# A change to a kernel

A Trainium2 kernel in Tile. Each change is traced through the code before it is run; then its result is given, and at the end why.

## The inputs

From the reference program:

~~~python
D_MODEL = 1024
BATCH = 1
SEQ = 512
DEPTH = 2
D_MIX = D_MODEL
M_WIDTH = D_MIX // 2
M_HEADDIM = 64
M_HEADS = M_WIDTH // M_HEADDIM
M_GROUPS = 2
M_HPG = M_HEADS // M_GROUPS
M_STATE = 128
M_CONV = 4
M_CHUNK = 128
M_CONV_DIM = M_WIDTH + 2 * M_GROUPS * M_STATE
M_PROJ = M_WIDTH + M_CONV_DIM + M_HEADS
S_WIDTH = D_MIX // 4
S_GROUP_CH = 16
S_GROUPS = S_WIDTH // S_GROUP_CH
S_STATE = 64
R_WIDTH = D_MIX - M_WIDTH - S_WIDTH
R_HEADDIM = 64
R_HEADS = R_WIDTH // R_HEADDIM
R_DECAY_LORA = 32
R_AAA_LORA = 32
R_GATE_LORA = 64
R_PROJ = 3 * R_WIDTH + R_DECAY_LORA + R_AAA_LORA + R_GATE_LORA
D_IN = M_PROJ + S_WIDTH + R_PROJ
D_FF = 2816
NORM_EPS = 1e-5
RWKV_GN_EPS = 64e-5
MACARON_WEIGHT = 0.5
kernel_name = 'hybrid_ssd_s5_rwkv7_macaron'
_first_inputs = setup_inputs
_narrow_inputs = setup_inputs
~~~

The reference program's inputs, by name, type and shape:

~~~text
x: float32 [1, 512, 1024]
ffn1_norm: float32 [2, 1024]
ffn1_wg: float32 [2, 1024, 2816]
ffn1_wu: float32 [2, 1024, 2816]
ffn1_wd: float32 [2, 2816, 1024]
mix_norm: float32 [2, 1024]
w_in: float32 [2, 1024, 2696]
w_out: float32 [2, 1024, 1024]
m_A_log: float32 [2, 8]
m_dt_bias: float32 [2, 8]
m_conv_w: float32 [2, 1024, 4]
m_conv_b: float32 [2, 1024]
m_D: float32 [2, 8]
m_norm_w: float32 [2, 512]
s_A_re: float32 [2, 16, 64]
s_A_im: float32 [2, 16, 64]
s_B_re: float32 [2, 16, 64, 16]
s_B_im: float32 [2, 16, 64, 16]
s_C_re: float32 [2, 16, 16, 64]
s_C_im: float32 [2, 16, 16, 64]
s_log_dt: float32 [2, 16]
s_D: float32 [2, 256]
s_glu_w: float32 [2, 256, 256]
s_glu_b: float32 [2, 256]
r_mu: float32 [2, 896]
r_w0: float32 [2, 256]
r_w2: float32 [2, 32, 256]
r_a0: float32 [2, 256]
r_a2: float32 [2, 32, 256]
r_g2: float32 [2, 64, 256]
r_k_k: float32 [2, 256]
r_k_a: float32 [2, 256]
r_r_k: float32 [2, 4, 64]
r_gn_w: float32 [2, 256]
r_gn_b: float32 [2, 256]
ffn2_norm: float32 [2, 1024]
ffn2_wg: float32 [2, 1024, 2816]
ffn2_wu: float32 [2, 1024, 2816]
ffn2_wd: float32 [2, 2816, 1024]
final_norm: float32 [1024]
~~~

## The kernel

This version passes the check below. Parts that the changes do not touch are left out, as marked.

~~~python
from contextlib import ExitStack
import numpy as np
import concourse.bass as bass
import concourse.tile as tile
from concourse import mybir
F32 = mybir.dt.float32
F32R = mybir.dt.float32r
I32 = mybir.dt.int32
AF = mybir.ActivationFunctionType
ALU = mybir.AluOpType
ADD, SUB, MUL, MAX, MIN = ALU.add, ALU.subtract, ALU.mult, ALU.max, ALU.min
PSUM = bass.MemoryType.PSUM
DRAM = bass.MemoryType.DRAM
L = 512
D = 1024
KD = D // 128
FF = 2816
KF = FF // 128
PARTS = ((0, 4), (4, 4), (8, 4), (12, 4), (16, 3), (19, 3))
EPS = 1e-5
EM = 0.6065306597126334
TAGS = {
    "x": (1024, 4), "hh": (512, 8), "hl": (512, 8),
    "raw": (1024, 3), "whi": (1024, 3), "wlo": (1024, 3),
    "rstd": (512, 1), "gain": (32, 2),
    "up": (515, 2), "tm": (512, 1), "kk": (512, 1), "sq": (512, 1), "y": (512, 1), "w": (512, 1),
    "sg": (512, 1), "g": (1024, 1), "p": (1056, 3), "kr": (512, 1), "bon": (1024, 1), "yf": (1024, 1),
    "bk": (2048, 1), "qr": (2048, 1), "bh": (2048, 1), "QG": (2048, 1), "ES": (2048, 1),
    "b0": (1024, 1), "b1": (1024, 1), "b2": (1024, 1), "b3": (1024, 1), "b4": (1024, 1), "b5": (1024, 1),
    "b6": (1024, 1),
}
RATIO = {"s5": 2.0, "tail": 1.0}
W = 6.0
RATES = [1.5] * 6 + [1.0] * 7
ENDS = "P0 L7 P1 L7 Q0 Q1 O0 O1"
STREAM = "C00 C01 C02 C03 K00 Z00 K01 C10 K02 C11 K03 Z01 C12 C13 Z10 K10 Z11"
SLACK = 5.0
PASSES = (4, 2), (6, 2), (0, 4)
LAG = 1
GATES = (14, 21), (10, 18), (10, 18)
BEHIND = mybir.DependencyInfo(mybir.DependencyClass.NoSync, mybir.DependencyReason.DATA)
BANKS = {"mm": 3, "mr": 2, "mc": 1, "ms": 2}
CB = {}
PB = {}
def constants():
    p = np.arange(128)[:, None]
    f = np.arange(128)[None, :]
    t32 = np.arange(32)[None, :]
    p32 = p % 32
    parts = [
        ("ident", p == f),
        ("tri", p <= f),
        ("low", p > f),
        ("ones", np.ones((128, 128))),
        ("blk64", (p // 64) == (f // 64)),
        ("mqr", np.concatenate([p32 < t32, p32 <= t32], 1)),
        ("eye32", p32 == t32),
        ("eye64", (p % 64) == np.arange(64)[None, :]),
    ]
    for s in (2, 4, 8, 16, 1):
        m = (p32 // (2 * s) == t32 // (2 * s)) & (p32 % (2 * s) < s) & (t32 % (2 * s) >= s)
        parts.append((f"e{s}", m))
    parts.append(("sel", (p < 16) & ((p % 8) == np.arange(8)[None, :])))
    parts.append(("eye16", (p < 16) & (p == np.arange(16)[None, :])))
    parts.append(("heads", (p // 64) == np.arange(2)[None, :]))
    sgn = np.where(p < 64, 1.0, -1.0)
    parts.append(("sgn", sgn))
    parts.append(("nsgn", -sgn))
    o = 0
    for n, a in parts:
        CB[n] = (o, a.shape[1])
        o += a.shape[1]
    return np.concatenate([np.asarray(a, np.float32) for _, a in parts], 1)
def pack(parts, where):
    o = 0
    for n, a in parts:
        where[n] = (o, a.shape[1])
        o += a.shape[1]
    return np.concatenate([a for _, a in parts], 1)
def layout(z):
    n = z["w_in"].shape[0]
    col = lambda v: v.reshape(-1, 128).T
    rep = lambda v: np.tile(v.reshape(1, -1), (128, 1))
    dup = lambda a: np.concatenate([a, a], 0)
    cat = lambda a, b: np.concatenate([a, b], 0)
    gains, par, s5p, s5b = [], [], [], []
    for i in range(n):
        gains.append(pack([
            ("n1", col(z["ffn1_norm"][i])),
            ("nm", col(z["mix_norm"][i])),
            ("n2", col(z["ffn2_norm"][i])),
            ("fn", col(z["final_norm"])),
        ], PB))
        par.append(pack([
            ("cw", z["m_conv_w"][i].reshape(8, 128, 4).transpose(1, 0, 2).reshape(128, 32)),
            ("cb", col(z["m_conv_b"][i])),
            ("D", col(np.repeat(z["m_D"][i], 64))),
            ("nw", col(z["m_norm_w"][i])),
# ... lines 99 to 119 left out
    def tiles(w):
        k, m = w.shape[1:]
        return w.reshape(n, k // 128, 128, m // 128, 128).transpose(0, 3, 2, 1, 4)
    zz, xbc, dt, s, r = np.split(z["w_in"], [512, 1536, 1544, 1800], axis=2)
    t = lambda a, j: a[:, :, 128 * j:128 * j + 128]
    w_in = np.concatenate([s, t(r, 6), t(r, 2), t(r, 0), t(r, 4), t(r, 3), t(r, 1), t(r, 5)]
                          + [q for g in range(2) for q in (xbc[:, :, 256 * g:256 * g + 256], t(xbc, 4 + g),
                                                           t(xbc, 6 + g), zz[:, :, 256 * g:256 * g + 256])], 2)
    out = {
# ... lines 129 to 131 left out
        "w_in": tiles(w_in), "w_out": tiles(z["w_out"]),
        "w_dt": dt.reshape(n, KD, 128, 8).transpose(0, 2, 1, 3),
    }
    for f in ("ffn1", "ffn2"):
# ... lines 136 to 138 left out
class Kernel:
    def __init__(self, tc, a, out):
        self.tc, self.nc, self.a, self.out = tc, tc.nc, a, out
        self.pin = None
        self.ahead, self.gates, self.subs = [], [], []
    def t(self, tag, shape, dt=F32):
        n, bufs = TAGS[tag]
        v = self.sb.tile([128, n], dt, tag=tag, name=tag, bufs=bufs)
        f = 1
        for s in shape[1:]:
            f *= s
        assert f <= n, (tag, shape)
        v = v[0:shape[0], 0:f]
        if len(shape) == 3:
            v = v.rearrange("p (a b) -> p a b", b=shape[2])
        elif len(shape) == 4:
            v = v.rearrange("p (a b c) -> p a b c", b=shape[2], c=shape[3])
        return v
    def x_tiles(self):
        return [q for _ in range(KD // 2) for q in (lambda x: (x[:, 0], x[:, 1]))(self.t("x", [128, 2, L]))]
    def small(self, name, shape, dt=F32):
        return self.sb.tile(list(shape), dt, tag=name, name=name, bufs=1)
    def bank(self, tag, *shape):
        v = self.ps.tile([128, 512], F32, tag=tag, name=tag, bufs=BANKS[tag])
        if not shape:
            return v
        f = 1
        for s in shape:
            f *= s
        v = v[:, 0:f]
        if len(shape) == 2:
            return v.rearrange("p (a b) -> p a b", b=shape[1])
        if len(shape) == 3:
            return v.rearrange("p (a b c) -> p a b c", b=shape[1], c=shape[2])
        return v
    def k(self, n):
        o, w = CB[n]
        return self.cst[:, o:o + w]
    def p(self, n, j=None):
        o, w = PB[n]
        return self.P[:, o:o + w] if j is None else self.P[:, o + j:o + j + 1]
    def gn(self, n, j):
        o = PB[n][0]
        return self.gains[:, o + j:o + j + 1]
    def fetch_w(self, src, k, m, cut):
        raw = self.t("raw", [128, k, m])
        for q in cut:
            self.nc.sync.dma_start(out=raw[:, q], in_=src[:, q])
        return raw
    def load_w(self, src, k, m):
# ... lines 189 to 196 left out
        for q in cut:
            nc.scalar.activation(out=hi[:, q], in_=raw[:, q], func=AF.Copy)
            sub = nc.vector.tensor_tensor(out=lo[:, q], in0=raw[:, q], in1=hi[:, q].bitcast(F32), op=SUB)
            self.behind(sub, self.subs.pop(0) if self.subs else None)
        return hi, lo
    def behind(self, ins, name):
        if name is not None:
            self.tc.add_manual_dep(ins.ins, name, BEHIND, reason="issue order")
    def gemm(self, ps, w, act, ks=None):
        nc = self.nc
        hi, lo = w
        last = len(act) - 1
        for k in ks or range(len(act)):
            ah, al = act[k]
            first = nc.tensor.matmul(out=ps, lhsT=hi[:, k], rhs=ah, start=(k == 0), stop=False)
            self.behind(first, self.gates.pop(0) if self.gates else self.pin)
            nc.tensor.matmul(out=ps, lhsT=hi[:, k], rhs=al, start=False, stop=False)
            nc.tensor.matmul(out=ps, lhsT=lo[:, k], rhs=ah, start=False, stop=(k == last))
    def split(self, src, hi, lo):
        self.nc.scalar.activation(out=hi, in_=src, func=AF.Copy)
        self.nc.vector.tensor_tensor(out=lo, in0=src, in1=hi.bitcast(F32), op=SUB)
    def split_h(self, src):
        hh, hl = self.t("hh", [128, L], F32R), self.t("hl", [128, L], F32R)
        v = lambda a: a if len(src.shape) == 2 else a.rearrange("p (c t) -> p c t", t=src.shape[2])
        self.split(src, v(hh), v(hl))
        return hh, hl
    def rsqrt(self, v, y, a):
        V = self.nc.vector
        V.tensor_scalar(out=y.bitcast(I32), in0=v.bitcast(I32), scalar1=-0.5, scalar2=1597463007.0, op0=MUL, op1=ADD)
        for _ in range(3):
            V.scalar_tensor_tensor(out=a, in0=y, scalar=-0.5, in1=y, op0=MUL, op1=MUL)
            V.tensor_tensor(out=a, in0=a, in1=v, op=MUL)
            V.scalar_tensor_tensor(out=y, in0=a, scalar=1.5, in1=y, op0=ADD, op1=MUL)
    def row_sums(self, parts, bank):
        b = self.bank(bank, 4)
        for i in range(4):
            for k, a in enumerate(parts):
                self.nc.tensor.matmul(out=b[:, i:i + 1], lhsT=a[:, 128 * i:128 * i + 128], rhs=self.k("ones")[:, 0:1],
                                      start=(k == 0), stop=(k == len(parts) - 1))
        return b
    def token_rstd(self, b, n, tag):
        v, y, a = (self.small(f"rr{tag}{q}", [128, 4]) for q in "vya")
        self.nc.vector.tensor_scalar(out=v, in0=b, scalar1=1.0 / n, scalar2=EPS, op0=MUL, op1=ADD)
        self.rsqrt(v, y, a)
        return y
    def row_rstd(self, b, n, out, dg, bank):
        nc = self.nc
        y = self.token_rstd(b, n, bank)
        dg = dg.rearrange("p (i t) -> p i t", i=4)
        last = nc.vector.tensor_tensor(out=dg, in0=self.k("ident").unsqueeze(1).to_broadcast([128, 4, 128]),
                                       in1=y.unsqueeze(2).to_broadcast([128, 4, 128]), op=MUL)
        b = self.bank(bank)
        nc.tensor.matmul(out=b, lhsT=self.k("ones"), rhs=dg, start=True, stop=True)
        nc.scalar.activation(out=out, in_=b, func=AF.Copy)
        return last
    def sum_squares(self, xs):
        nc = self.nc
        acc = None
        for k, x in enumerate(xs):
            sq = self.t("up", [128, L])
            nc.scalar.activation(out=sq, in_=x, func=AF.Square)
            if acc is not None:
                a2 = self.t("y" if k % 2 else "w", [128, L])
                nc.gpsimd.tensor_tensor(out=a2, in0=acc, in1=sq, op=ADD)
                sq = a2
            acc = sq
        return acc
    def norm(self, gain, gates):
        nc = self.nc
        act = []
        for k in range(KD):
            hi, lo = self.t("hh", [128, L], F32R), self.t("hl", [128, L], F32R)
            g = self.gn(gain, k)
            nc.scalar.activation(out=hi, in_=self.x[k], func=AF.Copy, scale=g)
            nc.vector.scalar_tensor_tensor(out=lo, in0=self.x[k], scalar=g, in1=hi.bitcast(F32), op0=MUL, op1=SUB)
            act.append((hi, lo))
# ... lines 273 to 275 left out
        self.gates = [None] * gates[0] + [self.last(mybir.EngineType.PE)]
        dg = self.row_rstd(b, D, rstd, self.t("tm", [128, L]), "mr")
        self.gates += [None] * (gates[1] - len(self.gates)) + [self.last(mybir.EngineType.PE)]
        self.subs = [None] * 3 + [dg.ins.name] * 2
        return act, rstd
    def ffn(self, gain, f, i):
# ... lines 282 to 286 left out
        for k0, nk in PARTS:
            gs = []
            for j in range(k0, k0 + nk):
# ... lines 290 to 300 left out
                g = (g[:, 0:L], g[:, L:2 * L])
                self.split(u, *g)
                gs.append(g)
            for m in range(KD):
# ... lines 305 to 308 left out
    def mix(self, i):
# ... lines 310 to 312 left out
        xd = self.dp.tile([KD, 128, L], F32, tag="xd", name="xd")
# ... lines 314 to 323 left out
        def proj(j, post):
            w = self.load_w(w_in[j], KD, 128)
            ps = self.bank("mm")
            for k in range(KD):
                self.gemm(ps, w, act, [k])
                yield 0.64
            post(ps)
        def project(k0, nk, m):
            if k0 == PASSES[0][0] and m % 2 == 0:
                x = self.t("x", [128, 2, L])
                for j in range(2):
                    xs.append(x[:, j])
                    nc.sync.dma_start(out=x[:, j], in_=xd[m + j])
            w = self.load_w(w_out[m, :, k0:k0 + nk], nk, 128)
            ps = self.bank("mm")
            for q in range(nk):
                self.gemm(ps, w, ys[k0:k0 + nk], [q])
                yield 0.64
            nc.vector.tensor_tensor(out=xs[m], in0=ps, in1=xs[m], op=ADD)
        conv = lambda g, j: proj(9 + 6 * g + j, lambda ps: self.ssd_conv(ps, g, j))
        gate = lambda g, j: proj(13 + 6 * g + j, lambda ps: self.ssd_z(ps, g, j))
        def stream():
# ... lines 346 to 350 left out
            for ct in range(2):
                yield from proj(3 + 3 * ct, lambda ps: self.rwkv_k(ps, ct))
                yield from proj(4 + 3 * ct, lambda ps: self.rwkv_r(ps, ct))
                yield from proj(5 + 3 * ct, lambda ps: self.rwkv_v(ps, ct))
            ps = self.bank("ms")
            wd = self.small("wdt", [128, KD, 8])
            wd2 = self.small("wdt2", [128, KD, 2, 8], F32R)
            nc.sync.dma_start(out=wd, in_=self.a["w_dt"][i])
            nc.scalar.activation(out=wd2[:, :, 0], in_=wd, func=AF.Copy)
            nc.vector.tensor_tensor(out=wd2[:, :, 1], in0=wd, in1=wd2[:, :, 0].bitcast(F32), op=SUB)
            for k, (ah, al) in enumerate(act):
                nc.tensor.matmul(out=ps[0:16], lhsT=wd2[:, k], rhs=ah, start=(k == 0), stop=False)
                nc.tensor.matmul(out=ps[0:16], lhsT=wd2[:, k], rhs=al, start=False, stop=(k == KD - 1))
# ... lines 364 to 405 left out
        def passes(n):
            for k0, nk in n:
                if k0 + nk == KD:
                    ys[6:8] = [self.split_h(self.bon[:, ct]) for ct in range(2)]
                for m in range(KD):
                    yield from project(k0, nk, m)
        def tail():
            for c in range(4):
                if f"K1{c}" not in STREAM:
                    yield from self.ssd_chunk(1, c)
# ... lines 416 to 424 left out
    def last(self, engine):
        return next(q for q in reversed(self.nc.cur_bb.bb.instructions) if q.engine == engine).name
    def last_pe(self):
        return self.last(mybir.EngineType.PE)
    def rwkv_pre(self):
        nc = self.nc
        self.mu1 = self.small("mu1", [128, 7])
        nc.vector.tensor_scalar(out=self.mu1, in0=self.p("mu"), scalar1=-1.0, scalar2=1.0, op0=MUL, op1=ADD)
        self.wa = self.small("wa", [128, 4])
        o = PB["w0"][0]
        assert PB["a0"][0] == o + 2
        nc.vector.tensor_scalar(out=self.wa, in0=self.P[:, o:o + 4], scalar1=0.5, scalar2=None, op0=MUL)
        self.ka1 = self.small("ka1", [128, 2])
        nc.vector.tensor_scalar(out=self.ka1, in0=self.p("ka"), scalar1=-1.0, scalar2=1.0, op0=MUL, op1=ADD)
    def shifted(self, ps, j, out):
        nc = self.nc
        up = self.t("up", [128, L + 1])
        tm = self.t("tm", [128, L])
        nc.gpsimd.memset(up[:, 0:1], 0.0)
        nc.vector.tensor_tensor(out=up[:, 1:], in0=ps, in1=self.rstd, op=MUL)
        nc.scalar.activation(out=tm, in_=up[:, 1:], func=AF.Copy, scale=self.mu1[:, j:j + 1])
        nc.vector.scalar_tensor_tensor(out=out, in0=up[:, 0:L], scalar=self.p("mu", j), in1=tm, op0=MUL, op1=ADD)
    def sigmoid(self, t):
        self.nc.gpsimd.tensor_scalar(out=t, in0=t, scalar1=0.5, scalar2=0.5, op0=MUL, op1=ADD)
    def rwkv_l(self, ps):
# ... lines 450 to 459 left out
        self.rg = self.t("g", [128, 2, L])
        self.LC = self.small("LC", [128, 2, 16])
        rst = self.t("kk", [128, 16, 32])
        nc.gpsimd.memset(rst, 1.0)
        nc.gpsimd.memset(rst[:, :, 0:1], 0.0)
        rst = rst.rearrange("p c t -> p (c t)")
        sgs = []
        for ct in range(2):
# ... lines 468 to 478 left out
            nc.tensor.matmul(out=b, lhsT=w[64:128], rhs=Lt[64:128], start=True, stop=True)
            nc.scalar.activation(out=self.rg[:, ct], in_=b, func=AF.Copy)
            nc.vector.tensor_tensor_scan(out=sg, data0=rst, data1=sg, initial=0.0, op0=MUL, op1=ADD)
            nc.gpsimd.memset(self.Lam[:, ct, :, 0:1], 1.0)
            sgs.append(sg)
        for ct, sg in enumerate(sgs):
            nc.scalar.activation(out=self.Lam[:, ct, :, 1:33], in_=sg.rearrange("p (c t) -> p c t", t=32),
                                 func=AF.Exp, scale=-EM)
            nc.scalar.activation(out=self.iL[:, ct], in_=sg, func=AF.Exp, scale=EM)
        nc.gpsimd.tensor_copy(out=self.LC, in_=self.Lam[:, :, :, 32])
    def rwkv_k(self, ps, ct):
        nc = self.nc
# ... lines 491 to 499 left out
        kk, sq, w = (self.t(n, [128, L]) for n in ("kk", "sq", "w"))
        nc.scalar.activation(out=kk, in_=k, func=AF.Copy, scale=self.p("kk", ct))
        nc.scalar.activation(out=sq, in_=kk, func=AF.Square)
        b = self.bank("mr", 4, 2)
        for i in range(4):
            nc.tensor.matmul(out=b[:, i], lhsT=sq[:, 128 * i:128 * i + 128], rhs=self.k("heads"), start=True, stop=True)
        v, n, a1 = (self.small("kn" + q, [128, 4, 2]) for q in "vna")
        nc.vector.tensor_scalar(out=v, in0=b, scalar1=1e-24, scalar2=None, op0=MAX)
        self.rsqrt(v, n, a1)
        y = self.t("y", [128, 4, 2, 64])
        nc.vector.tensor_copy(out=y, in_=n.unsqueeze(3).to_broadcast([128, 4, 2, 64]))
        y, b = y.rearrange("p i h d -> p i (h d)"), self.bank("mr", 4, 128)
        for i in range(4):
# ... lines 513 to 517 left out
        nc.vector.tensor_tensor(out=v32(qr[:, 0]), in0=v32(kk), in1=Lam[:, :, 0:32], op=MUL)
        nc.gpsimd.tensor_tensor(out=kk, in0=kk, in1=a, op=MUL)
        nc.vector.tensor_tensor(out=bk[:, 0], in0=kk, in1=iL, op=MUL)
        nc.vector.tensor_tensor(out=bk[:, 1], in0=k, in1=iL, op=MUL)
        for q in range(2):
            nc.gpsimd.tensor_tensor(out=v32(bh[:, q]), in0=v32(bk[:, q]),
                                    in1=self.LC[:, ct].unsqueeze(2).to_broadcast([128, 16, 32]), op=MUL)
    def rwkv_r(self, ps, ct):
        nc = self.nc
        v32 = lambda a: a.rearrange("p (c t) -> p c t", t=32)
        if ct == 0:
            self.bon = self.t("bon", [128, 2, L])
        x = self.t("kk", [128, L])
        self.shifted(ps, ct, x)
        nc.vector.tensor_tensor(out=v32(self.qr[:, ct, 1]), in0=v32(x), in1=self.Lam[:, ct, :, 1:33], op=MUL)
        nc.vector.scalar_tensor_tensor(out=x, in0=x, scalar=self.p("rk", ct), in1=self.rk, op0=MUL, op1=MUL)
        b = self.bank("mr")
        nc.tensor.matmul(out=b, lhsT=self.k("blk64"), rhs=x, start=True, stop=True)
        nc.scalar.activation(out=self.bon[:, ct], in_=b, func=AF.Copy)
    def rwkv_v(self, ps, ct):
        self.shifted(ps, ct + 4, self.rv[:, ct])
        self.nc.gpsimd.tensor_tensor(out=self.bon[:, ct], in0=self.bon[:, ct], in1=self.rv[:, ct], op=MUL)
    def to_tok(self, src, out):
        nc = self.nc
        for n in range(2):
            b = self.bank("mr").rearrange("p (i c d) -> p i c d", i=2, c=2)
            for i in range(2):
                for ct in range(2):
                    o = (2 * n + i) * 128
                    nc.tensor.transpose(b[:, i, ct], src(ct)[:, o:o + 128], self.k("ident"))
            nc.scalar.activation(out=out[:, 2 * n:2 * n + 2], in_=b.rearrange("p i c (h d) -> p i (c h) d", h=2),
                                 func=AF.Copy)
    def rwkv_core(self):
        nc = self.nc
# ... lines 552 to 560 left out
        TT, XE = (self.t("x", [128, 32, 32]).rearrange("p (s j) t -> p s j t", s=2) for _ in range(2))
        MB, MK = (self.t("x", [128, 16, 64]).rearrange("p j (s t) -> p j s t", s=2) for _ in range(2))
        E = self.t("ES", [128, 64, 32]).rearrange("p (s j) t -> p s j t", s=4)
        T, Tt, X, E1 = TT[:, 0], TT[:, 1], XE[:, 0], XE[:, 1]
        eb = lambda n: self.k(n).unsqueeze(1).to_broadcast([128, 8, 32])
        mask = self.k("mqr").rearrange("p (s t) -> p s t", s=2).unsqueeze(1).to_broadcast([128, 4, 2, 32])
        for q, M in ((0, MB), (1, MK)):
            for h in range(2):
# ... lines 569 to 579 left out
                if q == 0:
                    H = half[h]
                    nc.vector.tensor_tensor(out=E1[:, H], in0=MB[:, H, 0], in1=eb("e1"), op=MUL)
                    for n, s in enumerate((2, 4, 8, 16)):
                        nc.gpsimd.tensor_tensor(out=E[:, n, H], in0=MB[:, H, 0], in1=eb(f"e{s}"), op=MUL)
                    nc.vector.tensor_tensor(out=Tt[:, H], in0=eb("eye32"), in1=E1[:, H], op=SUB)
                    nc.vector.transpose(out=f(T[:, H]), in_=f(Tt[:, H]))
                yield 1.6
        def mm(lh, rh):
            b = self.bank("mr", 8, 32)
            for j in range(8):
                for s in blk:
                    nc.tensor.matmul(out=b[s, j], lhsT=lh[s, j], rhs=rh[s, j], start=True, stop=True)
            return b
        QB = self.t("QG", [128, 16, 128]).rearrange("p j (s d) -> p j s d", s=2)
# ... lines 595 to 597 left out
        for n in range(4):
            for H in half:
                px = mm(E[:, n, H], T[:, H])
                nc.scalar.activation(out=X[:, H], in_=px, func=AF.Copy)
                yield 1.1
            if n < 3:
# ... lines 604 to 614 left out
            if n == 1:
                for H in half:
                    pb = self.bank("mr", 8, 64)
                    for j in range(8):
                        for s in blk:
                            nc.tensor.matmul(out=pb[s, j], lhsT=MK[s, H.start + j, 0], rhs=vt[s, H.start + j],
                                             start=True, stop=True)
                    nc.scalar.activation(out=QB[:, H, 1], in_=pb, func=AF.Copy)
                    yield 1.5
        TQ = self.t("bh", [128, 16, 128]).rearrange("p j (s d) -> p j s d", s=2)
        for g in range(4):
# ... lines 626 to 629 left out
            if g % 2:
                nc.scalar.activation(out=TQ[:, 4 * g:4 * g + 4], in_=pb, func=AF.Copy)
            else:
                nc.vector.tensor_copy(out=TQ[:, 4 * g:4 * g + 4], in_=pb)
            yield 1.0
        self.r_tiles = bt, vt, kt, MB, MK, TQ
    def rwkv_ends(self):
# ... lines 637 to 643 left out
        S = self.t("ES", [128, 32, 64]).rearrange("p (c h) d -> p c h d", c=16)
        Y1 = self.t("x", [128, 16, 64])
        for ct in range(2):
            nc.gpsimd.tensor_tensor(out=Pm[:, :, ct], in0=self.k("eye64").unsqueeze(1).to_broadcast([128, 16, 64]),
                                    in1=self.LC[:, ct].unsqueeze(2).to_broadcast([128, 16, 64]), op=MUL)
        nc.gpsimd.memset(S[:, 0], 0.0)
        def PG(h):
            by_b = lambda a, b: a.rearrange("p (i b) h d -> p i b h d", b=4)[:, 2 * h:2 * h + 2, b]
            for bb in ((0, 1), (2, 3)):
# ... lines 653 to 671 left out
                for b in bb:
                    nc.vector.tensor_tensor(out=by_b(Pm, b), in0=pb[b][:, 0], in1=by_b(Pm, b), op=ADD)
                    nc.scalar.activation(out=by_b(Gm, b), in_=pb[b][:, 1], func=AF.Copy)
                yield 1.3
        def YQ(h):
# ... lines 677 to 688 left out
            for j in range(8):
                J = 8 * h + j
# ... lines 691 to 694 left out
                if j == 3:
                    yield 1.5
            nc.scalar.activation(out=Y1[:, 8 * h:8 * h + 8], in_=pb, func=AF.Copy)
            yield 1.5
        def chain():
            nc.gpsimd.tensor_copy(out=S[:, 1], in_=Gm[:, 0])
            for c in range(1, 15):
                if c % 4 == 1:
                    pc = self.bank("mc", 4, 2, 64)
                q = pc[:, (c - 1) % 4]
                for ct in range(2):
                    for o in hd:
                        nc.tensor.matmul(out=q[o, ct], lhsT=Pm[o, c, ct], rhs=S[o, c, ct], start=True, stop=True)
                nc.vector.tensor_tensor(out=S[:, c + 1], in0=q, in1=Gm[:, c], op=ADD)
                yield 0.4
        def out(h):
# ... lines 711 to 717 left out
                                             rhs=S[hd[hp], c, ct], start=True, stop=True)
            y = self.t("y" if h else "kk", [128, 8, 64])
            sq = self.t("w" if h else "sq", [128, 8, 64])
            for hp in range(2):
                pick = lambda a: a.rearrange("p (i h) d -> p i h d", h=2)[:, :, hp]
                nc.vector.tensor_tensor(out=pick(y), in0=bs[hp].rearrange("p i c d -> p (i c) d"),
                                        in1=pick(Y1[:, 8 * h:8 * h + 8]), op=ADD)
            m, v, n, a = (self.small(f"gn{q}{h}", [128, 8]) for q in "mvna")
            wide = lambda a: a.unsqueeze(2).to_broadcast([128, 8, 64])
            nc.vector.tensor_reduce(out=m, in_=y, axis=mybir.AxisListType.X, op=ADD)
            nc.vector.tensor_scalar(out=m, in0=m, scalar1=-1.0 / 64, scalar2=None, op0=MUL)
            nc.vector.tensor_tensor(out=y, in0=y, in1=wide(m), op=ADD)
            nc.scalar.activation(out=sq, in_=y, func=AF.Square)
            nc.vector.tensor_reduce(out=v, in_=sq, axis=mybir.AxisListType.X, op=ADD)
            nc.vector.tensor_scalar(out=v, in0=v, scalar1=1.0 / 64, scalar2=64e-5, op0=MUL, op1=ADD)
            self.rsqrt(v, n, a)
            nc.vector.tensor_tensor(out=y, in0=y, in1=wide(n), op=MUL)
            yield 1.6
            y, b = y.rearrange("p (i c h) d -> p i c (h d)", i=2, c=2), self.bank("mr", 2, 2, 128)
            for ct in range(2):
                for i in range(2):
                    nc.tensor.transpose(b[:, ct, i], y[:, i, ct], self.k("ident"))
            for ct in range(2):
                o, g = (q[:, ct, 256 * h:256 * h + 256] for q in (self.bon, self.rg))
                nc.vector.scalar_tensor_tensor(out=o, in0=b[:, ct].rearrange("p i t -> p (i t)"),
                                               scalar=self.p("gw", ct), in1=o, op0=MUL, op1=ADD)
                nc.vector.scalar_tensor_tensor(out=o, in0=o, scalar=self.p("gb", ct), in1=g, op0=ADD, op1=MUL)
            yield 0.4
        links = chain()
        for q in ENDS.split():
            n = int(q[1:])
            if q[0] == "L":
                for _ in range(n):
                    yield next(links)
            else:
                yield from {"P": PG, "Q": YQ, "O": out}[q[0]](n)
    def ssd_dt(self, ps):
        nc = self.nc
        d16 = self.t("w", [16, L])
        nc.vector.tensor_tensor(out=d16, in0=ps, in1=self.rstd[0:16], op=MUL)
        b = self.bank("ms", 4, 8)
        for c in range(4):
            nc.tensor.matmul(out=b[:, c], lhsT=d16[:, 128 * c:128 * c + 128], rhs=self.k("sel")[0:16],
                             start=True, stop=True)
        s3 = [128, 4, 8]
        x, e, w, dt, dA = (self.small("dt" + n, s3) for n in "xewda")
        V = nc.vector
        V.tensor_tensor(out=x, in0=b, in1=self.p("db").unsqueeze(1).to_broadcast(s3), op=ADD)
        V.tensor_scalar(out=w, in0=x, scalar1=-1.0, scalar2=None, op0=MUL)
        V.tensor_tensor(out=w, in0=x, in1=w, op=MIN)
        nc.scalar.activation(out=e, in_=w, func=AF.Exp)
        V.tensor_scalar(out=w, in0=e, scalar1=2.0, scalar2=None, op0=ADD)
        V.reciprocal(out=w, in_=w)
        V.tensor_tensor(out=e, in0=e, in1=w, op=MUL)
        V.tensor_tensor(out=w, in0=e, in1=e, op=MUL)
        f = lambda a: a.rearrange("p c h -> p (c h)")
        V.tensor_scalar(out=dt, in0=w, scalar1=2.0 / 19, scalar2=None, op0=MUL)
        for n in (17, 15, 13, 11, 9, 7, 5, 3):
            V.scalar_tensor_tensor(out=f(dt), in0=f(dt), scalar=2.0 / n, in1=f(w), op0=ADD, op1=MUL)
        V.scalar_tensor_tensor(out=f(dt), in0=f(dt), scalar=2.0, in1=f(e), op0=ADD, op1=MUL)
        V.scalar_tensor_tensor(out=f(dt), in0=f(x), scalar=0.0, in1=f(dt), op0=MAX, op1=ADD)
        ea = self.small("ea", [128, 8])
        nc.scalar.activation(out=ea, in_=self.p("al"), func=AF.Exp)
        V.scalar_tensor_tensor(out=dA, in0=dt, scalar=-1.0, in1=ea.unsqueeze(1).to_broadcast(s3), op0=MUL, op1=MUL)
        b = self.bank("ms", 3, 32)
        for n, m in enumerate(("tri", "low", "ones")):
            nc.tensor.matmul(out=b[:, n], lhsT=self.k(m), rhs=f(dA), start=True, stop=True)
        ex = self.small("ex", [128, 3, 4, 8])
        nc.scalar.activation(out=ex.rearrange("p n c h -> p n (c h)"), in_=b, func=AF.Exp)
        self.dt, self.dA, self.eA, self.dec, self.cdec = dt, dA, ex[:, 0], ex[:, 1], ex[:, 2]
    def ssd_conv(self, ps, g, j):
        nc = self.nc
        if j == 0:
            self.xs[g] = self.t(f"b{g}", [128, 2, L])
        if j == 2:
            self.BC = self.t("b2", [128, 2, L])
        ch = (2 * g, 2 * g + 1, 4 + g, 6 + g)[j]
        x = self.xs[g][:, j] if j < 2 else self.BC[:, j - 2]
        up = self.t("up", [128, L + 3])
        nc.gpsimd.memset(up[:, 0:3], 0.0)
        nc.vector.tensor_tensor(out=up[:, 3:], in0=ps, in1=self.rstd, op=MUL)
        o = PB["cw"][0] + 4 * ch
        w = [self.P[:, o + q:o + q + 1] for q in range(4)]
        nc.scalar.activation(out=x, in_=up[:, 0:L], func=AF.Identity, scale=w[0], bias=self.p("cb", ch))
        for q in range(1, 4):
            nc.vector.scalar_tensor_tensor(out=x, in0=up[:, q:q + L], scalar=w[q], in1=x, op0=MUL, op1=ADD)
        nc.scalar.activation(out=x, in_=x, func=AF.Silu)
    def ssd_chunk(self, g, c):
        nc = self.nc
        s4, s2 = [128, 4, 128], [128, 4, 64]
        H = slice(4 * g, 4 * g + 4)
        tk = slice(128 * c, 128 * c + 128)
        if c == 0:
            self.ED = self.t("b3", [128, 2, 4, 128])
            self.rz = self.t("b4", [128, 2, L])
            self.XX = self.t("b5", [128, 4, 4, 64])
            self.B6 = self.t("b6", [128, 8, 128])
            self.S = self.rz[:, 1].rearrange("p (q h d) -> p q h d", q=2, h=4)
        q = c % 2
        ED, rt = self.ED[:, q], self.rz[:, 0].rearrange("p (h t) -> p h t", h=4)
        X, Xd = self.XX[:, q], self.XX[:, 2 + q]
        Bt, cb = self.B6[:, q], self.B6[:, 2 + q]
        yo = self.B6[:, 4 + 2 * q:6 + 2 * q].rearrange("p a (h d) -> p (a h) d", h=2)
        B, C = self.BC[:, 0], self.BC[:, 1]
        nc.gpsimd.tensor_tensor(out=rt, in0=self.k("tri").unsqueeze(1).to_broadcast(s4),
                                in1=self.dA[:, c, H].unsqueeze(2).to_broadcast(s4), op=MUL)
        b = self.bank("ms", 4, 128)
        nc.tensor.matmul(out=b, lhsT=self.k("low"), rhs=rt, start=True, stop=True)
        nc.scalar.activation(out=ED, in_=b, func=AF.Exp)
        yield 0.85
        b = self.bank("ms", 4, 128)
        for j in range(2):
            nc.tensor.transpose(b[:, j], self.xs[g][:, j, tk], self.k("ident"))
        nc.tensor.transpose(b[:, 2], B[:, tk], self.k("ident"))
        nc.tensor.matmul(out=b[:, 3], lhsT=B[:, tk], rhs=C[:, tk], start=True, stop=True)
        nc.vector.tensor_tensor(out=X, in0=b[:, 0:2].rearrange("p j (h d) -> p (j h) d", h=2),
                                in1=self.dt[:, c, H].unsqueeze(2).to_broadcast(s2), op=MUL)
        nc.vector.tensor_tensor(out=cb, in0=b[:, 3], in1=self.k("tri"), op=MUL)
        nc.vector.tensor_tensor(out=ED, in0=ED, in1=cb.unsqueeze(1).to_broadcast(s4), op=MUL)
        if c < 3:
            nc.scalar.activation(out=Bt, in_=b[:, 2], func=AF.Copy)
            nc.gpsimd.tensor_tensor(out=Xd, in0=X, in1=self.dec[:, c, H].unsqueeze(2).to_broadcast(s2), op=MUL)
        yield 0.55
        b = self.bank("ms", 2, 4, 64)
        if c:
            nc.tensor.matmul(out=b[:, 1], lhsT=C[:, tk], rhs=self.S[:, q], start=True, stop=True)
            nc.vector.tensor_tensor(out=yo, in0=b[:, 1], in1=self.eA[:, c, H].unsqueeze(2).to_broadcast(s2), op=MUL)
        if c < 3:
            nc.tensor.matmul(out=b[:, 0], lhsT=Bt, rhs=Xd, start=True, stop=True)
            Sn = self.S[:, 1 - q]
            if c == 0:
                nc.vector.tensor_copy(out=Sn, in_=b[:, 0])
            else:
                nc.gpsimd.tensor_tensor(out=Sn, in0=self.S[:, q],
                                        in1=self.cdec[:, c, H].unsqueeze(2).to_broadcast(s2), op=MUL)
                nc.vector.tensor_tensor(out=Sn, in0=b[:, 0], in1=Sn, op=ADD)
        yield 0.9
        b = self.bank("ms", 2, 128)
        for j in range(2):
            for hp in range(2):
                nc.tensor.matmul(out=b[64 * hp:64 * hp + 64, j], lhsT=X[:, 2 * j + hp], rhs=ED[:, 2 * j + hp],
                                 start=True, stop=(c == 0), skip_group_check=True)
            if c:
                nc.tensor.matmul(out=b[:, j], lhsT=yo[:, 2 * j:2 * j + 2], rhs=self.k("ident"),
                                 start=False, stop=True, skip_group_check=True)
        for j in range(2):
            x = self.xs[g][:, j, tk]
            nc.vector.scalar_tensor_tensor(out=x, in0=x, scalar=self.p("D", 2 * g + j), in1=b[:, j], op0=MUL, op1=ADD)
        yield 0.85
    def ssd_z(self, ps, g, j):
        nc = self.nc
        if j == 0:
            self.zz = [None, None]
        z = self.zz[j] = self.t("kr" if j else "sg", [128, L])
        nc.vector.tensor_tensor(out=z, in0=ps, in1=self.rstd, op=MUL)
        nc.scalar.activation(out=z, in_=z, func=AF.Silu)
    def ssd_gate(self, g):
        if g == 0:
            self.ym = []
        for j in range(2):
# ... lines 878 to 880 left out
            self.ym.append(y)
        b = self.row_sums(self.zz, "ms")
        if g == 0:
            self.ysum = self.small("ysum", [128, 4])
            self.nc.vector.tensor_copy(out=self.ysum, in_=b)
        else:
            self.nc.vector.tensor_tensor(out=self.ysum, in0=b, in1=self.ysum, op=ADD)
    def ssd_norm(self):
        nc = self.nc
        rs = self.t("rstd", [128, L])
        self.row_rstd(self.ysum, 512, rs, self.t("tm", [128, L]), "ms")
        for j, y in enumerate(self.ym):
            nc.vector.scalar_tensor_tensor(out=y, in0=y, scalar=self.p("nw", j), in1=rs, op0=MUL, op1=MUL)
        return self.ym
    def exp_exact(self, x, out, k, r, q, ki):
        V = self.nc.vector
# ... lines 897 to 907 left out
    def s5_tables(self, i):
        nc = self.nc
        V, G = nc.vector, nc.gpsimd
        sp = self.small("s5p", [128, 4, 16])
        nc.sync.dma_start(out=sp, in_=self.a["s5p"][i].rearrange("p (n g) -> p n g", n=4))
        sm = self.t("sg", [128, L])
        nxt = [128]
        def t():
            o = nxt[0]
            nxt[0] += 16
            return sm[:, o:o + 16]
        pw = (lambda a: (a[:, 0], a[:, 1]))(self.t("g", [128, 2, L]))
        v9 = lambda j: pw[j // 3][:, 144 * (j % 3):144 * (j % 3) + 144].rearrange("p (d g) -> p d g", g=16)
        PR, PI, SR, SI, NI, NR = (v9(j) for j in range(6))
        up = self.small("s5r", [128, 2, 8, 16])
        RR, RI = up[:, 0], up[:, 1]
        m1, m2 = (sm[:, 64 * j:64 * j + 64].rearrange("p (d g) -> p d g", g=16) for j in range(2))
        are, aim, ldt = (sp[:, j] for j in range(3))
        dt, mag, th, kq, co, si, w, w2 = (t() for _ in range(8))
        e1, e2, e3 = (t() for _ in range(3))
        ei = self.small("s5i", [128, 16], I32)
        self.exp_exact(ldt, dt, e1, e2, e3, ei)
        V.tensor_tensor(out=w, in0=are, in1=dt, op=MUL)
        self.exp_exact(w, mag, e1, e2, e3, ei)
        V.tensor_tensor(out=th, in0=aim, in1=dt, op=MUL)
        V.tensor_scalar(out=kq, in0=th, scalar1=0.15915494309189535, scalar2=None, op0=MUL)
        V.tensor_scalar(out=kq, in0=kq, scalar1=12582912.0, scalar2=None, op0=ADD)
# ... lines 935 to 948 left out
        def cmul(xr, xi, yr, yi, zr, zi, t1, t2):
            G.tensor_tensor(out=t1, in0=xr, in1=yr, op=MUL)
            G.tensor_tensor(out=t2, in0=xi, in1=yi, op=MUL)
            G.tensor_tensor(out=zr, in0=t1, in1=t2, op=SUB)
            G.tensor_tensor(out=t1, in0=xr, in1=yi, op=MUL)
            G.tensor_tensor(out=t2, in0=xi, in1=yr, op=MUL)
            G.tensor_tensor(out=zi, in0=t1, in1=t2, op=ADD)
        for b in (1, 2, 4):
            br = lambda a: a[:, b:b + 1].to_broadcast([128, b, 16])
            cmul(PR[:, 1:b + 1], PI[:, 1:b + 1], br(PR), br(PI), PR[:, b + 1:2 * b + 1], PI[:, b + 1:2 * b + 1],
                 m1[:, :b], m2[:, :b])
# ... lines 960 to 986 left out
        for h in range(2):
# ... lines 988 to 995 left out
            for q in (2 * h, 2 * h + 1):
# ... lines 997 to 1001 left out
                nc.sync.dma_start(out=bc, in_=self.a["s5b"][i][q])
                cb = lambda a: a[:, gs].unsqueeze(2).to_broadcast(n3)
                def axpy(o, a, x, b, y):
                    G.tensor_tensor(out=o, in0=x, in1=cb(a), op=MUL)
                    G.tensor_tensor(out=b1, in0=y, in1=cb(b), op=MUL)
                    G.tensor_tensor(out=o, in0=o, in1=b1, op=ADD)
# ... lines 1008 to 1012 left out
                def axpy4(o, a, x, b, y):
                    pw4 = lambda a: a[:, :, gs].rearrange("p d g -> p g d").unsqueeze(3).to_broadcast(n4)
                    c4 = lambda a: a.unsqueeze(2).to_broadcast(n4)
                    G.tensor_tensor(out=o, in0=c4(x), in1=pw4(a), op=MUL)
                    G.tensor_tensor(out=tmp, in0=c4(y), in1=pw4(b), op=MUL)
                    G.tensor_tensor(out=o, in0=o, in1=tmp, op=ADD)
# ... lines 1019 to 1021 left out
                dd = kr[0:16, 0:64].rearrange("p (g h) -> p g h", g=4)
                G.tensor_tensor(out=dd, in0=self.k("eye16")[0:16].unsqueeze(1).to_broadcast([16, 4, 16]),
                                in1=sp[0:16, 3, gs].unsqueeze(2).to_broadcast([16, 4, 16]), op=MUL)
                yield
                b = self.bank("ms", 4, 128)
                for j in range(4):
                    nc.tensor.transpose(b[:, j], W[:, j].rearrange("p t h -> p (t h)"), self.k("ident"))
                nc.scalar.activation(out=Et[:, gh], in_=b, func=AF.Copy)
                b = self.bank("ms", 4, 8, 16)
                for j in range(4):
                    nc.tensor.matmul(out=b[0:16, j, 0], lhsT=Bs[:, j], rhs=Lz[:, j], start=True, stop=False)
# ... lines 1033 to 1035 left out
                Vs = self.t("p", [16, 4, 8, 16])
                nc.scalar.activation(out=Vs, in_=b[0:16], func=AF.Copy)
                for j in range(8):
                    nc.scalar.dma_start(out=Kt[16 * j:16 * j + 16, gh, j:, :], in_=Vs[:, :, 0:8 - j, :])
        cT, sT, dT = (self.t(q, [128, 16, 64]) for q in ("b4", "b5", "b6"))
        c2, s2 = t(), t()
        def unit():
            G.tensor_tensor(out=w, in0=co, in1=co, op=MUL)
            G.tensor_tensor(out=w2, in0=si, in1=si, op=MUL)
            G.tensor_tensor(out=w, in0=w, in1=w2, op=ADD)
            G.tensor_scalar(out=w, in0=w, scalar1=-0.5, scalar2=1.5, op0=MUL, op1=ADD)
            G.tensor_tensor(out=co, in0=co, in1=w, op=MUL)
            G.tensor_tensor(out=si, in0=si, in1=w, op=MUL)
        def square():
            cmul(co, si, co, si, c2, s2, w, w2)
            G.tensor_copy(out=co, in_=c2)
            G.tensor_copy(out=si, in_=s2)
            unit()
# ... lines 1054 to 1060 left out
        for n in range(6):
            b = 1 << n
            bb = lambda a: a.unsqueeze(2).to_broadcast([128, 16, b])
            cmul(cT[:, :, 0:b], sT[:, :, 0:b], bb(co), bb(si), cT[:, :, b:2 * b], sT[:, :, b:2 * b],
                 r1[:, :, :b], r2[:, :, :b])
            if n < 5:
                square()
        G.memset(dT[:, :, 0:1], 0.0)
        G.tensor_copy(out=dT[:, :, 1:], in_=mag.unsqueeze(2).to_broadcast([128, 16, 63]))
        self.s5 = halves, cT, sT, dT
    def s5_u(self, ps, ct):
        nc = self.nc
        if ct == 0:
            self.ud = self.dp.tile([256, 8, 64], F32, tag="ud", name="ud")
# ... lines 1075 to 1083 left out
    def s5_core(self):
# ... lines 1085 to 1090 left out
        for h in range(2):
            Et = halves[h][0]
            bp = self.bank("ms", 8, 64)
            for j in range(8):
                u = u8[:, 8 * h + j]
# ... lines 1096 to 1102 left out
        nc.vector.tensor_tensor(out=z, in0=z, in1=z2, op=ADD)
        nc.vector.tensor_tensor_scan(out=f(z2), data0=f(dT), data1=f(z), initial=0.0, op0=MUL, op1=ADD)
        nc.gpsimd.memset(A1[:, :, 0:1], 0.0)
        nc.gpsimd.memset(z[:, :, 0:1], 0.0)
        nc.vector.tensor_tensor(out=A1[:, :, 1:], in0=z2[:, :, 0:63], in1=cT[:, :, 0:63], op=MUL)
        nc.vector.tensor_tensor(out=z[:, :, 1:], in0=z2[:, :, 0:63], in1=sT[:, :, 0:63], op=MUL)
        yield 1.0
        yd = self.dp.tile([16, 16, 8, 64], F32, tag="yd", name="yd")
        y8 = u8
        for h in range(2):
            _, Kt, L1, L2 = halves[h]
            b = self.bank("ms", 8, 64)
            for j in range(8):
                g = 8 * h + j
                nc.tensor.matmul(out=b[:, j], lhsT=Kt[:, j], rhs=u8[:, g], start=True, stop=False)
                nc.tensor.matmul(out=b[:, j], lhsT=L1[:, j], rhs=A1[:, g], start=False, stop=False)
                nc.tensor.matmul(out=b[:, j], lhsT=L2[:, j], rhs=z[:, g], start=False, stop=True)
                if j % 4 == 3:
                    yield 1.2
            nc.scalar.activation(out=y8[:, 8 * h:8 * h + 8], in_=b, func=AF.Gelu_apprx_tanh)
        for j in range(8):
            nc.sync.dma_start(out=yd[:, :, j].rearrange("g h c -> h g c"), in_=y8[16 * j:16 * j + 16])
        self.yf = (lambda a: (a[:, 0], a[:, 1]))(self.t("yf", [128, 2, L]))
        for ct in range(2):
            nc.sync.dma_start(out=self.yf[ct], in_=yd[8 * ct:8 * ct + 8].rearrange("g h t c -> (g h) (t c)"))
    def s5_out(self):
        nc = self.nc
        o = PB["glu"][0]
        bs = []
        for m in range(2):
            b = self.bank("ms")
            for k in range(2):
                q = o + 256 * k + 128 * m
                nc.tensor.matmul(out=b, lhsT=self.P[:, q:q + 128], rhs=self.yf[k], start=(k == 0), stop=(k == 1))
            bs.append(b)
        ys = []
        for m in range(2):
            sg = self.t("up", [128, L])
            nc.scalar.activation(out=sg, in_=bs[m], func=AF.Sigmoid, bias=self.p("gl", m))
            nc.vector.tensor_tensor(out=sg, in0=self.yf[m], in1=sg, op=MUL)
            ys.append(sg.rearrange("p (t c) -> p c t", t=8))
        return ys
    def consts(self):
        self.cst = self.small("cst", list(self.a["cst"].shape))
        self.nc.sync.dma_start(out=self.cst, in_=self.a["cst"])
    def layer_params(self, i):
        self.gains = self.t("gain", [128, 32])
        self.nc.sync.dma_start(out=self.gains, in_=self.a["gains"][i])
    def layer_params2(self, i):
        self.P = self.sb.tile([128, self.a["par"].shape[2]], F32, tag="par", name="par", bufs=1)
        self.nc.sync.dma_start(out=self.P, in_=self.a["par"][i])
    def run(self):
        nc = self.nc
        with ExitStack() as es:
            self.sb = es.enter_context(self.tc.tile_pool(name="sb", bufs=1))
            self.ps = es.enter_context(self.tc.tile_pool(name="ps", bufs=1, space=PSUM))
            self.dp = es.enter_context(self.tc.tile_pool(name="dp", bufs=1, space=DRAM))
            self.x = self.x_tiles()
            warm = self.small("warm", [128, 1])
            nc.gpsimd.memset(warm, 0.0)
            nc.scalar.activation(out=warm, in_=warm, func=AF.Copy)
            self.layer_params(0)
            for k in range(KD):
                nc.sync.dma_start(out=self.x[k], in_=self.a["xT"][k])
                if k in (0, 3):
                    w = self.a["ffn1_wu" if k else "ffn1_wg"][0][0]
                    cut = [slice(0, KD)] if k else [slice(0, 4), slice(4, 8)]
                    self.ahead.append((self.fetch_w(w, KD, 128, cut), cut))
            self.consts()
            depth = self.a["w_in"].shape[0]
            for i in range(depth):
                if i:
                    self.layer_params(i)
                f = self.ffn("n1", "ffn1", i)
                next(f)
                tables = self.s5_tables(i)
                for _ in f:
                    next(tables, None)
                for _ in tables:
                    pass
                self.layer_params2(i)
                self.mix(i)
                for _ in self.ffn("n2", "ffn2", i):
                    pass
            self.finish()
    def finish(self):
        nc = self.nc
        acc = self.sum_squares(self.x[:7])
        sq = self.t("up", [128, L])
        nc.scalar.activation(out=sq, in_=self.x[7], func=AF.Square)
        y = self.token_rstd(self.row_sums([acc, sq], "mr"), D, "mr")
        s3 = [128, 2, 128]
        bs = []
        for h in range(2):
            dg = self.t("hh", s3)
            nc.vector.tensor_tensor(out=dg, in0=self.k("ident").unsqueeze(1).to_broadcast(s3),
                                    in1=y[:, 2 * h:2 * h + 2].unsqueeze(2).to_broadcast(s3), op=MUL)
            bs.append(self.bank("mr", 256))
            nc.tensor.matmul(out=bs[h], lhsT=self.k("ones"), rhs=dg.rearrange("p i t -> p (i t)"), start=True, stop=True)
        for h in range(2):
            t = slice(256 * h, 256 * h + 256)
# ... lines 1204 to 1209 left out
def kernel(**inputs):
# ... lines 1211 to 1214 left out
    aps = {k: nc.dram_tensor(f"in_{k}", v.shape, mybir.dt.from_np(v.dtype), kind="ExternalInput").ap()
           for k, v in arrays.items()}
    out = nc.dram_tensor("out_0", (KD, 128, L), F32, kind="ExternalOutput").ap()
# ... lines 1218 to 1223 left out
~~~

## The check

Each version is built for the chip and then run in the instruction-level simulator with its race detector on. The run must end, and the outputs must be finite and agree with the reference within bounds. A version can fail by a data race, a semaphore race, a deadlock, NaN or inf, wrong values, a read of memory that it has not written, or a refusal by the build. The simulator fills memory that was never written with NaN and refuses most reads of bytes that still belong to an earlier tile. Tile gives a tile its slot at its first write; tiles of one tag take their slots in the order in which the code first writes them, while other ready work may be reordered; a deadlock over slots is found when the kernel is built.

## Change 1, to the kernel above

~~~diff
--- before.py
+++ after.py
@@ -27,7 +27,7 @@
     "sg": (512, 1), "g": (1024, 1), "p": (1056, 3), "kr": (512, 1), "bon": (1024, 1), "yf": (1024, 1),
     "bk": (2048, 1), "qr": (2048, 1), "bh": (2048, 1), "QG": (2048, 1), "ES": (2048, 1),
     "b0": (1024, 1), "b1": (1024, 1), "b2": (1024, 1), "b3": (1024, 1), "b4": (1024, 1), "b5": (1024, 1),
-    "b6": (1024, 1),
+    "b6": (1024, 1), "st": (512, 1),
 }
 RATIO = {"s5": 2.0, "tail": 1.0}
 W = 6.0
@@ -779,6 +779,8 @@
         ea = self.small("ea", [128, 8])
         nc.scalar.activation(out=ea, in_=self.p("al"), func=AF.Exp)
         V.scalar_tensor_tensor(out=dA, in0=dt, scalar=-1.0, in1=ea.unsqueeze(1).to_broadcast(s3), op0=MUL, op1=MUL)
+        self.dAr = self.small("dAr", [128, 2, 4, 8], F32R)
+        self.split(dA, self.dAr[:, 0], self.dAr[:, 1])
         b = self.bank("ms", 3, 32)
         for n, m in enumerate(("tri", "low", "ones")):
             nc.tensor.matmul(out=b[:, n], lhsT=self.k(m), rhs=f(dA), start=True, stop=True)
@@ -809,22 +811,25 @@
         tk = slice(128 * c, 128 * c + 128)
         if c == 0:
             self.ED = self.t("b3", [128, 2, 4, 128])
-            self.rz = self.t("b4", [128, 2, L])
+            self.rz = self.t("b4", [128, 2, L], F32R)
             self.XX = self.t("b5", [128, 4, 4, 64])
             self.B6 = self.t("b6", [128, 8, 128])
-            self.S = self.rz[:, 1].rearrange("p (q h d) -> p q h d", q=2, h=4)
+            self.S = self.t("st", [128, 2, 4, 64])
         q = c % 2
-        ED, rt = self.ED[:, q], self.rz[:, 0].rearrange("p (h t) -> p h t", h=4)
+        ED, rt = self.ED[:, q], self.rz.rearrange("p n (h t) -> p n h t", h=4)
         X, Xd = self.XX[:, q], self.XX[:, 2 + q]
         Bt, cb = self.B6[:, q], self.B6[:, 2 + q]
         yo = self.B6[:, 4 + 2 * q:6 + 2 * q].rearrange("p a (h d) -> p (a h) d", h=2)
         B, C = self.BC[:, 0], self.BC[:, 1]
-        nc.gpsimd.tensor_tensor(out=rt, in0=self.k("tri").unsqueeze(1).to_broadcast(s4),
-                                in1=self.dA[:, c, H].unsqueeze(2).to_broadcast(s4), op=MUL)
-        b = self.bank("ms", 4, 128)
-        nc.tensor.matmul(out=b, lhsT=self.k("low"), rhs=rt, start=True, stop=True)
+        for n in range(2):
+            nc.gpsimd.tensor_tensor(out=rt[:, n], in0=self.k("tri").unsqueeze(1).to_broadcast(s4),
+                                    in1=self.dAr[:, n, c, H].bitcast(F32).unsqueeze(2).to_broadcast(s4), op=MUL)
+        b = self.bank("ms")
+        for n in range(2):
+            nc.tensor.matmul(out=b, lhsT=self.lowr, rhs=self.rz[:, n], start=(n == 0), stop=(n == 1))
+        b = b.rearrange("p (h t) -> p h t", h=4)
         nc.scalar.activation(out=ED, in_=b, func=AF.Exp)
-        yield 0.85
+        yield 0.43
         b = self.bank("ms", 4, 128)
         for j in range(2):
             nc.tensor.transpose(b[:, j], self.xs[g][:, j, tk], self.k("ident"))
@@ -1145,6 +1150,8 @@
     def consts(self):
         self.cst = self.small("cst", list(self.a["cst"].shape))
         self.nc.sync.dma_start(out=self.cst, in_=self.a["cst"])
+        self.lowr = self.small("lowr", [128, 128], F32R)
+        self.nc.scalar.activation(out=self.lowr, in_=self.k("low"), func=AF.Copy)
     def layer_params(self, i):
         self.gains = self.t("gain", [128, 32])
         self.nc.sync.dma_start(out=self.gains, in_=self.a["gains"][i])
~~~

### Trace

1. Hunks in order.
 - TAGS gains `"st": (512, 1)`.
 - `ssd_dt` adds small tile `dAr`, [128,2,4,8] F32R, filled by `split`.
 - `ssd_chunk` makes `rz` (tag b4) F32R, moves `S` from `rz[:, 1]` to tag st, and gives `rt` two halves.
 - The mask product becomes two GpSimd instructions, the single `low` matmul becomes two in one ms bank, and the yield goes from 0.85 to 0.43.
 - `consts` adds small tile `lowr`, [128,128] F32R, written by ScalarE.

2. Writers of the new names. `lowr` is written from `self.k("low")` after the `cst` DMA, in `consts`, which `run` calls before the layer loop. Its tile dependency on `cst` covers the load. `dAr[:, 0]` is written by the activation and `dAr[:, 1]` by the vector subtract, both shaped [128,4,8] like `dA`. They come right after `dA` is formed. All 64 elements per partition are written before chunk 0 reads `dAr[:, n, c, H]`, so this closes.

3. Shapes. For g=1, c=3, H is 4:8 and `self.dAr[:, n, 3, 4:8]` is [128,4], broadcast to [128,4,128]. `rt` is [128,2,4,128] and `rt[:, n]` is [128,4,128]. `self.rz[:, n]` is [128,512], and `bank("ms")` is [128,512]. The later rearrange with h=4 gives t=128, the shape of `ED`. Both matmul operands are F32R, and the output is one 2 KiB bank. GpSimd touches SBUF only. The shapes close.

4. Could the accumulation leave stale PSUM? At n=0 `start=True, stop=False` and at n=1 `start=False, stop=True`, with no other TensorE write into this tile between them in the code. The Trainium skill's PSUM page says the first flag clears the bits over the bank and that later matmuls add where they are set. Both write all 128 partitions and 512 columns, so the second adds onto the first.

5. Are the values right? `low` and `tri` hold 0 and 1, which rounding does not alter. The high part is rounded and the low part is the remainder of `dA`. Each is multiplied by 0 or 1, so their matmul sum restores `dA` to about the precision of the split used by `gemm`. The exponential input keeps its meaning, and no fault in the numbers appears.

6. Does the moved state read unwritten bytes? At c=0, q=0, `Sn = self.S[:, 1]` receives `b[:, 0]`. At c=1, q=1, that half is read and `S[:, 0]` is written by GpSimd, then added to by VectorE. At c=2, `S[:, 0]` is read and `S[:, 1]` is rewritten. At c=3, `S[:, 1]` is read and nothing is written. Every read half has a writer one chunk earlier.

7. Could the one st slot be taken too early? The STREAM order puts K03 before K10. The second st tile is first written in K10 after the first tile's last read in K03, so the release can occur. The b4 tile was already whole-slot owned, and its two halves are now both rewritten every chunk. The matmuls read them before the next chunk's tracked overwrite. No slot cycle appears.

8. Does SBUF have room? The growth per partition is st 512·4 = 2048, dAr 64·4 = 256 and lowr 128·4 = 512, together 2816 bytes. The TAGS total before the change, in elements:
 - x, hh, hl: 12288. raw, whi, wlo: 9216. Running 21504.
 - rstd 512, gain 64, up 1030, then tm, kk, sq, y, w 2560: running 25670.
 - sg 512, g 1024, p 3168, kr 512, bon 1024, yf 1024: running 32934.
 - bk, qr, bh, QG, ES: 10240. b0 to b6: 7168. Total 50342, or 201368 bytes.

9. Next comes `cst`: five 128-wide entries 640, mqr 64, eye32 32, eye64 64, five e masks 160, sel 8, eye16 16, heads 2, sgn and nsgn 2. That is 988 elements, 3952 bytes. Running total: 205320.

10. The printed small tiles, in bytes: the two rr sets 96, warm 4, wdt 256, wdt2 512, mu1 28, wa 16, ka1 8, LC 128, kn 96, gn 256, dt 640, ea 32, ex 384, ysum 16, s5p 256, s5r 1024, s5i 64. The sum is 3816, and the running total is 209136. Each name is its own tag with `bufs=1` in the single pool `sb`, so none of them shares a slot with another.

11. `par` is partly left out in `layout`, so only a floor can be formed from printed uses. `glu` is indexed at `o + 256 * k + 128 * m` with 128 columns, hence 512 elements. cw 32, cb 8, D 4 and nw 4 give 48. db and al are 8 each. mu is 7. w0 and a0 take 4. ka, kk, rk, gw, gb and gl take 2 each, 12 in all. The floor is 599 elements, 2396 bytes. The floor for the whole pool before the change is 211532 bytes.

12. The limit: the Trainium skill's SBUF page gives 224 KiB active less 16 KiB of DMA descriptor scratch, about 208 KiB, which is 212992 bytes. Before the change the floor leaves 1460 bytes, so the passing version fits if the unseen `par` entries are small. A further 256-wide entry for the `w[64:128]` operand of `rwkv_l` would take 1024 of them. After the change the floor is 211532 + 2816 = 214348 bytes, 1356 over the limit, before any padding or unseen `par` column.

13. Could something release the room? The diff shrinks no TAGS entry: b4 keeps 1024 elements although `S` left it. `lowr` does not replace `low` in `cst`, and `dA` stays. Nothing printed enlarges the usable area. The setup lines in `kernel` are left out, so an altered scratch size cannot be excluded, but no printed line shows one.

14. Weighing. Data flow, PSUM flags, slot order and shapes all hold. The certain difficulty is the space sum, which does not depend on the schedule and is met at allocation, before any simulation. The forecast is that the build refuses the kernel for lack of SBUF. The remaining doubt is the exact usable limit.

Verdict before the run: the build refuses it (chance of passing: 14 in 100).

### Result

The version was refused by the build.

~~~text
ValueError: Not enough space for pool "sb" with 210.5625 kb per partition, max_allocated=0 in MemoryType.SB. There was 207.8740234375 kb per partition left
  Pool allocated at kernel.py:1164
  line 1226, in kernel: Kernel(tc, aps, out).run()
  line 1163, in run: with ExitStack() as es:
~~~

## Trying a fix

Steps 8 to 14 found this. The message puts pool "sb" at 210.5625 kb, 215616 bytes, against 207.8740234375 kb, about 212863: some 2753 too many. Step 8's 2816 new bytes explain it; the earlier pool of 212800 had 63 bytes spare. S, `dAr` and `lowr` need existing room.

~~~diff
--- before.py
+++ after.py
@@ -28,5 +28,5 @@
     "bk": (2048, 1), "qr": (2048, 1), "bh": (2048, 1), "QG": (2048, 1), "ES": (2048, 1),
     "b0": (1024, 1), "b1": (1024, 1), "b2": (1024, 1), "b3": (1024, 1), "b4": (1024, 1), "b5": (1024, 1),
-    "b6": (1024, 1), "st": (512, 1),
+    "b6": (1024, 1), "s5r": (256, 1),
 }
 RATIO = {"s5": 2.0, "tail": 1.0}
@@ -355,5 +355,5 @@
             ps = self.bank("ms")
             wd = self.small("wdt", [128, KD, 8])
-            wd2 = self.small("wdt2", [128, KD, 2, 8], F32R)
+            wd2 = self.t("s5r", [128, KD, 2, 8], F32R)
             nc.sync.dma_start(out=wd, in_=self.a["w_dt"][i])
             nc.scalar.activation(out=wd2[:, :, 0], in_=wd, func=AF.Copy)
@@ -780,5 +780,5 @@
         nc.scalar.activation(out=ea, in_=self.p("al"), func=AF.Exp)
         V.scalar_tensor_tensor(out=dA, in0=dt, scalar=-1.0, in1=ea.unsqueeze(1).to_broadcast(s3), op0=MUL, op1=MUL)
-        self.dAr = self.small("dAr", [128, 2, 4, 8], F32R)
+        self.dAr = self.t("s5r", [128, 2, 4, 8], F32R)
         self.split(dA, self.dAr[:, 0], self.dAr[:, 1])
         b = self.bank("ms", 3, 32)
@@ -815,5 +815,5 @@
             self.XX = self.t("b5", [128, 4, 4, 64])
             self.B6 = self.t("b6", [128, 8, 128])
-            self.S = self.t("st", [128, 2, 4, 64])
+            self.S = self.t("tm", [128, 2, 4, 64])
         q = c % 2
         ED, rt = self.ED[:, q], self.rz.rearrange("p n (h t) -> p n h t", h=4)
@@ -925,5 +925,5 @@
         v9 = lambda j: pw[j // 3][:, 144 * (j % 3):144 * (j % 3) + 144].rearrange("p (d g) -> p d g", g=16)
         PR, PI, SR, SI, NI, NR = (v9(j) for j in range(6))
-        up = self.small("s5r", [128, 2, 8, 16])
+        up = self.t("s5r", [128, 2, 8, 16])
         RR, RI = up[:, 0], up[:, 1]
         m1, m2 = (sm[:, 64 * j:64 * j + 64].rearrange("p (d g) -> p d g", g=16) for j in range(2))
~~~

Moving S to `tm` saves 2048 bytes; putting `wdt2` and `dAr` in the 1024-byte `s5r` slot saves 768. The pool returns to 212800 bytes. The `s5r` tiles live in turn: tables, dt projection, chunks. Printed `tm` uses end before K00 or begin in `ssd_norm`. The risk is a left-out `tm` use during the chunks, giving a slot deadlock, or a fault in the rounded matmuls that the refusal hid; both look less likely than a pass. Chance of passing: 80 in 100.

The patched version passed the check.

The run confirms that the shared slots cure the overrun; the patched version was not run on a chip. The change keeps its two-part matmul. "S, `dAr` and `lowr` need existing room" is false for `lowr`, which keeps its new 512 bytes; moving `wdt2` offsets them. That `tm` is free during the chunks, and that the `s5r` tiles live in turn, rested partly on left-out lines.

## Why change 1 failed

The rule comes from the code and the message: each tag placed without `offset=` holds its own slots, sized to its largest tile, and their sum over the pool must fit in the space that is left. `b4` keeps its 1024 elements after `S` leaves it, so the move frees nothing. Before the change `S` and `rt` shared that slot, and only the spare 63 bytes protected the passing kernel.

On a chip. The build refuses this version, so no program exists and nothing reaches a chip.

The trace in hindsight. The forecast was right. Step 12 decided it, on the sums of steps 8 to 11, whose totals of 50342, 3952, 3816 and 211532 recount correctly. One figure in step 12 is false: "about 208 KiB, which is 212992 bytes" as the limit. The build's limit is 129 bytes less, so the floor of 214348 is 1485 over, not "1356 over the limit", and before the change the floor left 1331 bytes, not 1460. The 256-wide entry in step 12 was a guess, and step 11 rested partly on the left-out `layout`. The floor left out 1268 bytes of the real need; how they divide between unseen columns and padding is not printed. The doubt in step 13 about an altered usable area is settled by the message.

To carry over. When a change adds tags to a nearly full single pool, add up every tag in bytes, times its slots, and count a buffer moved to a new tag as new space, less only what its old tag's slots give up. A move into an existing tag that is large enough adds no bytes, but the tiles that share its slots must be able to live in turn.
